# A change to a kernel

A Trainium2 kernel in Tile. Each change is traced through the code before it is run; then its result is given, and at the end why.

## The inputs

From the reference program:

~~~python
D_MODEL = 1024
BATCH = 1
SEQ = 1024
DEPTH = 1
MIX_WIDTH = D_MODEL
ATT_WIDTH = MIX_WIDTH // 2
GMLP_WIDTH = MIX_WIDTH - ATT_WIDTH
ATT_HEAD_DIM = 64
N_ATT_HEADS = ATT_WIDTH // ATT_HEAD_DIM
N_GMLP_GROUPS = 8
GMLP_GROUP_DIM = GMLP_WIDTH // N_GMLP_GROUPS
CHUNK = 128
Q_BLOCK = 128
D_FF = 2816
CONV_WIDTH = 3
EPS = 1e-6
Q_END = ATT_WIDTH
K_END = 2 * ATT_WIDTH
V_END = 3 * ATT_WIDTH
U_END = V_END + GMLP_WIDTH
G_END = U_END + GMLP_WIDTH
IN_COLS = G_END + N_ATT_HEADS
kernel_name = "fox_gmlp_convffn_hybrid"
_drawn_inputs = setup_inputs
def setup_inputs(seed: int = 0) -> dict:
    key = jax.random.key(seed)
    ks = jax.random.split(key, 16)
    f32 = jnp.float32
    x = jax.random.normal(ks[0], (BATCH, SEQ, D_MODEL), f32)
    norm_mix_g = 1.0 + 0.02 * jax.random.normal(ks[1], (DEPTH, D_MODEL), f32)
    w_in = jax.random.normal(ks[2], (DEPTH, D_MODEL, IN_COLS), f32) * D_MODEL ** -0.5
    b_forget = 2.0 + 0.5 * jax.random.normal(ks[3], (DEPTH, N_ATT_HEADS), f32)
    gmlp_norm_g = 1.0 + 0.02 * jax.random.normal(ks[4], (DEPTH, GMLP_WIDTH), f32)
    w_spatial = jax.random.normal(ks[5], (DEPTH, N_GMLP_GROUPS, CHUNK, CHUNK), f32) * CHUNK ** -0.5
    b_spatial = 1.0 + 0.1 * jax.random.normal(ks[6], (DEPTH, N_GMLP_GROUPS, CHUNK), f32)
    w_out = jax.random.normal(ks[7], (DEPTH, MIX_WIDTH, D_MODEL), f32) * MIX_WIDTH ** -0.5
    norm_ffn_g = 1.0 + 0.02 * jax.random.normal(ks[8], (DEPTH, D_MODEL), f32)
    w_up = jax.random.normal(ks[9], (DEPTH, D_MODEL, 2 * D_FF), f32) * D_MODEL ** -0.5
    conv_w = jax.random.normal(ks[10], (DEPTH, CONV_WIDTH, 2 * D_FF), f32) * CONV_WIDTH ** -0.5
    conv_b = 0.01 * jax.random.normal(ks[11], (DEPTH, 2 * D_FF), f32)
    w_down = jax.random.normal(ks[12], (DEPTH, D_FF, D_MODEL), f32) * D_FF ** -0.5
    norm_final_g = 1.0 + 0.02 * jax.random.normal(ks[13], (D_MODEL,), f32)
    return {"x": x, "norm_mix_g": norm_mix_g, "w_in": w_in, "b_forget": b_forget,
            "gmlp_norm_g": gmlp_norm_g, "w_spatial": w_spatial, "b_spatial": b_spatial,
            "w_out": w_out, "norm_ffn_g": norm_ffn_g, "w_up": w_up, "conv_w": conv_w,
            "conv_b": conv_b, "w_down": w_down, "norm_final_g": norm_final_g}
def setup_inputs(seed=0):
    import zlib
    import numpy as np
    out = dict(_drawn_inputs(seed))
    spreads = {}
    factors = {'norm_mix_g': 3.543,
     'gmlp_norm_g': 8.0,
     'norm_ffn_g': 4.552,
     'conv_b': 22.153,
     'norm_final_g': 7.537}
    for name, (base, spread) in spreads.items():
        noise = np.random.default_rng([zlib.crc32(name.encode()), seed]).standard_normal(out[name].shape)
        drawn = base * np.exp(spread * noise) if base else spread * noise
        out[name] = __import__('jax').numpy.asarray(drawn.astype(out[name].dtype))
    for name, factor in factors.items():
        out[name] = (out[name] * factor).astype(out[name].dtype)
    return out
~~~

## The kernel

This version passes the check below. Parts that the changes do not touch are left out, as marked.

~~~python
from contextlib import ExitStack
import concourse.bass as bass
import concourse.tile as tile
from concourse import mybir
from concourse.masks import make_identity
from concourse._compat import with_exitstack
F32 = mybir.dt.float32
F32R = mybir.dt.float32r
BF16 = mybir.dt.bfloat16
AF = mybir.ActivationFunctionType
ALU = mybir.AluOpType
AX = mybir.AxisListType
P = 128
EPS = 1e-6
BIG = 3.0e38
NFF = 22
WARM = 11
FILLS = {(-1, j): 1 for j in (5, 3, 2)} | {(h, s): 1 for h in range(6) for s in ((0, 2, 4) if h == 0 else (1, 4))}
FCFG = ("b", 4, 4)
C_G1, C_BS, C_CW = 0, 8, 16
C_CB = C_CW + 44 * 3
C_N = C_CB + 44
class Line:
    def __init__(self, eng, tc):
        self.eng, self.tc, self.on, self.last = eng, tc, False, None
# ... lines 26 to 31 left out
            def behind(*args, **kw):
                r = f(*args, **kw)
                after(self.tc, r, floor)
                return r
            return behind
        def call(*args, **kw):
            r = f(*args, **kw)
            if self.last is not None:
                after(self.tc, r, self.last)
            self.last = r
            return r
        return call
def after(tc, later, earlier):
    tc.add_manual_dep(later.ins, earlier.ins.name, mybir.DependencyInfo(
        mybir.DependencyClass.NoSync, mybir.DependencyReason.DATA), reason="order")
@with_exitstack
def block_kernel(ctx: ExitStack, tc: tile.TileContext, xT, xtok, wuv, wv0, wv1, wqk, cpk, bfv,
# ... lines 49 to 51 left out
    cst = ctx.enter_context(tc.tile_pool(name="cst", bufs=1))
    sml = ctx.enter_context(tc.tile_pool(name="sml", bufs=4))
    early = tc.alloc_tile_pool(name="early", bufs=1)
    raws = tc.alloc_tile_pool(name="raws", bufs=1, side="right")
    late = tc.alloc_tile_pool(name="late", bufs=1, side="right")
    drm = ctx.enter_context(tc.tile_pool(name="drm", bufs=1, space=bass.MemoryType.DRAM))
    FILL = FILLS
    FTAG, FB, BB = FCFG
    psa = tc.alloc_tile_pool(name="psa", bufs=4, space=bass.MemoryType.PSUM)
    uid = [0]
    def nm(s):
        uid[0] += 1
        return f"{s}_{uid[0]}"
    BUFS = {"x1": 2, "x2": 2, "t3": 1, "t2": 1, "t01": 1, "V": 4, "H": 4, "wy": 2, "gg": 2,
            "pt": 3, "G": 4, "A": 2, "whl": 4, "raw": 4}
    LATE = ("A", "G", "whl", "pt")
    def sb(tag, shape, dt=F32):
        return (raws if tag == "raw" else late if tag in LATE else early).tile(shape, dt, tag=tag, bufs=BUFS[tag], name=nm(tag))
    def bank():
        return psa.tile([P, 512], F32, tag="b", bufs=BB, name=nm("pb"))
    def fbank():
        return psa.tile([P, 512], F32, tag=FTAG, bufs=FB, name=nm("pf"))
    def sbank():
        return psa.tile([P, 512], F32, tag="s", name=nm("ps"))
    def f32(ap):
        return ap.bitcast(F32)
    cp = cst.tile([P, C_N], F32, name="cp")
    g1 = cst.tile([P, 8], F32, name="g1")
    act.dma_start(out=g1, in_=cpk[:, C_G1:C_G1 + 8])
    bs = cp[:, C_BS:C_BS + 8]
    eps = cst.tile([P, 1], F32, name="eps")
    one = cst.tile([P, 1], F32, name="one")
    lim = cst.tile([P, 1], F32, name="lim")
    dve.memset(eps, EPS)
    warm = sb("gg", [P, 512], BF16)
    dve.memset(warm, 0.0)
    act.activation(lim, eps, AF.Copy)
    wps = sbank()
    for _ in range(WARM):
# ... lines 91 to 93 left out
    ident = cst.tile([P, P], F32, name="ident")
    make_identity(nc, ident)
    maskb = cst.tile([P, P], BF16, name="maskb")
    pool.memset(maskb, 0.0)
    pool.affine_select(out=maskb, in_=maskb, pattern=[[-1, P]], compare_op=ALU.is_ge,
                       fill=BIG, base=0, channel_multiplier=1)
    pad = cst.tile([P, 17], F32, name="pad")
    dve.memset(pad, 0.0)
    zf = cst.tile([P, 8, 17], F32, name="zf")
    rstd1 = cst.tile([P, 8], F32, name="rstd1")
    ss1 = cst.tile([P, 8], F32, name="ss1")
    qd = drm.tile([8, 2, 64, 1024], F32, name="qd")
    kd = drm.tile([8, 2, 64, 1024], F32, name="kd")
    rbd = drm.tile([8, P], F32, name="rbd")
    ncr = drm.tile([8, 1024], F32, name="ncr")
    ncd = drm.tile([2, 8, 1024], F32, name="ncd")
    oned = drm.tile([2, 1024], F32, name="oned")
    vd = drm.tile([2, P, 4, 256], F32, name="vd")
    hpd = drm.tile([8, P, 1024], F32, name="hpd")
    h2d = drm.tile([8, P, 1024], F32, name="h2d")
    hx = drm.tile([NFF // 2, 8, P, 512], F32, name="hx")
    rsd = drm.tile([8, 8, P], F32, name="rsd")
    def split_w(src, hl, hi_eng="act", lo_eng="dve"):
        h, l = hl
        if hi_eng == "act":
            act.copy(h, src)
        elif hi_eng == "pool":
            pool.tensor_copy(h, src)
        else:
            dve.tensor_copy(h, src)
        eng = dve if lo_eng == "dve" else pool
        return eng.tensor_tensor(out=l, in0=src, in1=f32(h), op=ALU.subtract)
    gates = {}
    def behind(inst, key):
        if key in gates:
            after(tc, inst, gates[key])
    def xset(tags):
        return [sb(t, [P, 2, 2, 512], F32R) for t in tags]
    RAW = {n: [sb(t, [P, 2, 512]) for t in tags] for n, tags in (
        ("x21", ("V", "V")), ("x11", ("H", "H")), ("x22", ("x1", "x2")), ("x12", ("t3", "t2")))}
    XS = {n: xset(tags) for n, tags in (("B11", ("V", "V")), ("T2", ("H", "H")), ("B21", ("x1", "x2")))}
    def xs(n, hl, k):
        return XS[n][k // 2][:, hl, k % 2, :]
    def x2(n, hl, j):
        return XS[n][j][:, hl, :, :]
    def gk(k):
        return g1[:, k:k + 1]
    def xr(n, k):
        return RAW[n][k // 2][:, k % 2, :]
    def load_x(n, k, row, hf):
        sp.dma_start(out=xr(n, k), in_=xT[row * P:(row + 1) * P, hf * 512:hf * 512 + 512])
    lo, hi = slice(0, 512), slice(512, 1024)
    RTAG = ("wy", "wy", "whl", "whl", "whl", "whl")
    rn = [0]
    def ring(dt=F32R, n=512):
        rn[0] += 1
        return sb(RTAG[(rn[0] - 1) % 6], [P, 2, n], dt)
    def psq(tag):
        return psa.tile([P, 512], F32, tag="s" if tag in "ab" else "b", bufs=4, name=nm("q" + tag))
    def own(n, src, k, row):
        act.activation(xs(n, 0, k), src, AF.Copy, scale=gk(row))
        dve.scalar_tensor_tensor(out=xs(n, 1, k), in0=src, scalar=gk(row), in1=f32(xs(n, 0, k)),
                                 op0=ALU.mult, op1=ALU.subtract)
    def hl_of(n, j, src):
        act.copy(x2(n, 0, j), src)
        dve.tensor_tensor(out=x2(n, 1, j), in0=src, in1=f32(x2(n, 0, j)), op=ALU.subtract)
    tj = sb("G", [P, 2, 2, 512])
    tmp = [[sb("pt", [P, 2, 512]) for _ in range(3)], [sb("t01", [P, 2, 512]), tj[:, 0], tj[:, 1]]]
    ua = [sb("raw", [P, 2, 512]) for _ in range(4)]
    gb = []
    for k in range(4):
        load_x("x11", k, k, 0)
        sp.dma_start(out=ua[k][:, 0, :], in_=wuv[k, :, 0, :])
    sp.dma_start(out=cp, in_=cpk)
    for k in range(4):
        load_x("x21", k, 4 + k, 0)
        sp.dma_start(out=ua[k][:, 1, :], in_=wuv[k, :, 1, :])
    for k in range(4):
        load_x("x12", k, k, 1)
    for k in range(4):
        load_x("x22", k, 4 + k, 1)
    wl = sb("A", [P, 3, 2, 264])
    for k in range(3):
        sp.dma_start(out=wl[:, k], in_=wv0[k])
    wl3 = [sb("gg", [P, 264]) for _ in range(2)]
    for i in range(2):
        sp.dma_start(out=wl3[i], in_=wv0[3, :, i, :])
    for p_ in range(2):
        t = sb("G", [P, 2, 2, 512])
        for j in range(2):
            sp.dma_start(out=t[:, j], in_=wuv[2 * p_ + j, :, 2:4, :])
            gb.append(t[:, j])
    vgt = [sb("G", [P, 4, 512]) for _ in range(2)]
    ut = [sb("A", [P, 4, 512]) for _ in range(2)]
    def tsplit(src, gate=None, n=512, tag=None):
        w = sb(tag, [P, 2, n], F32R) if tag else ring(n=n)
        d = split_w(src, (w[:, 0], w[:, 1]))
        if gate:
            behind(d, gate)
        return w
    def tmul(banks, w, n, k, first, apart=False, ms_=range(4), own=True):
        ops = [(m, c) for m in ms_ for c in range(3)]
        for m, c in sorted(ops, key=lambda o: (o[1] > 0, o)) if apart else ops:
            ms = slice(m * P, (m + 1) * P)
            xi, wi = ((0, 0), (0, 1), (1, 0))[c]
            pe.matmul(banks[m], xs(n, xi, k)[:, ms], w[:, wi, :], start=(first and k == 0 and c == 0 and (own or m % 2 == 0)),
                      stop=(k == 3 and c == 2), skip_group_check=True)
    def tprod(banks, src, n, first):
        for k in range(4):
            tmul(banks, tsplit(src(k)), n, k, first)
    def gelu(t, tt):
        act.activation(t, t, AF.Gelu_apprx_tanh, scale=rstd1[:, tt:tt + 1])
    B = [bank() for _ in range(4)]
    S = [sbank() for _ in range(4)]
    act.on = dve.on = True
    for k in range(4):
        own("B11", xr("x11", k), k, k)
        tmul(B, tsplit(ua[k][:, 0, :]), "B11", k, True, apart=(k == 0))
    for k in range(4):
        own("B21", xr("x21", k), k, 4 + k)
        tmul(S, tsplit(ua[k][:, 1, :]), "B21", k, True)
    for m in range(4):
        act.copy(vgt[0][:, m, :], B[m])
    for j in range(2):
        dve.tensor_tensor(out=tmp[j][0], in0=RAW["x11"][j], in1=RAW["x12"][j], op=ALU.subtract)
    def half(banks):
        return [b[:, 0:264] for b in banks]
    def values_low(k):
        for i, n in ((0, "B11"), (1, "B21")):
            tmul(half(B), tsplit(wl[:, k, i, :] if k < 3 else wl3[i], n=264), n, k, i == 0)
    def keep(banks, hf):
        t = ring(F32).rearrange("p a (b c) -> p (a b) c", c=256)
        for m in range(4):
            act.copy(t[:, m, :], banks[m][:, 0:256])
            act.copy(zf[:, 4 * hf + m, 0:8], banks[m][:, 256:264])
        sp.dma_start(out=vd[hf], in_=t)
    def t2_of(j):
        t1, t2, t3 = tmp[j]
        for c in range(2):
            k = 2 * j + c
            act.activation(t3[:, c], xr("x22", k), AF.Copy, scale=gk(4 + k))
            dve.scalar_tensor_tensor(out=t2[:, c], in0=t1[:, c], scalar=gk(k), in1=t3[:, c],
                                     op0=ALU.mult, op1=ALU.add)
    values_low(0)
    t2_of(0)
    values_low(1)
    t2_of(1)
    hl_of("T2", 0, tmp[0][1])
    hl_of("T2", 1, tmp[1][1])
    values_low(2)
    for m in range(4):
        dve.tensor_tensor(out=ut[0][:, m, :], in0=S[m], in1=vgt[0][:, m, :], op=ALU.add)
    values_low(3)
    xq = sb("A", [P, 2, 1024])
    def squares(*tts):
        for tt in tts:
            t = xq[:, tt % 2, :]
            sp.dma_start(out=t, in_=xtok[tt * P:(tt + 1) * P, :])
            act.activation(t, t, AF.Square, accum_out=ss1[:, tt:tt + 1])
    s2 = []
    def sum23(k):
        a11, a21, a22 = ua[k][:, 0, :], gb[k][:, 0, :], gb[k][:, 1, :]
        s2.append(sb("gg", [P, 512]))
        dve.tensor_tensor(out=a11, in0=a21, in1=a11, op=ALU.add)
        dve.tensor_tensor(out=s2[k], in0=a11, in1=a22, op=ALU.add)
    def sum4(k):
        a12 = ua[k][:, 1, :]
        dve.tensor_tensor(out=a12, in0=s2[k], in1=a12, op=ALU.add)
    sum23(0)
    sum23(1)
    squares(0)
    tmul(S, tsplit(s2[0]), "T2", 0, True)
    tmul(S, tsplit(s2[1]), "T2", 1, True)
    squares(1, 2)
    for k in (2, 3):
        sum4(k - 2)
        sum23(k)
    for k in (2, 3):
        tmul(S, tsplit(s2[k]), "T2", k, True)
        squares(*((3,) if k == 2 else ()))
    keep(B, 0)
    squares(4)
    B, S = S, B
    for k in range(4):
        dve.scalar_tensor_tensor(out=xr("x12", k), in0=xr("x12", k), scalar=gk(k), in1=tmp[k // 2][2][:, k % 2],
                                 op0=ALU.mult, op1=ALU.subtract)
    XS["T3"] = xset(("x1", "x2"))
    for j in range(2):
        hl_of("T3", j, RAW["x12"][j])
        for k in (2 * j, 2 * j + 1):
            tmul(S, tsplit(ua[k][:, 0, :]), "T3", k, True)
        if j == 0:
            squares(5)
    for w in gb:
        dve.tensor_tensor(out=w[:, 0, :], in0=w[:, 0, :], in1=w[:, 1, :], op=ALU.add)
    XS["T1"] = xset(("H", "H"))
    for k in range(4):
        if k == 3:
            for m in range(4):
                dve.tensor_tensor(out=ut[1][:, m, :], in0=B[m], in1=vgt[0][:, m, :], op=ALU.subtract)
        own("T1", tmp[k // 2][0][:, k % 2], k, k)
        if k in (1, 2):
            squares(5 + k)
    for k in range(4):
        tmul(B, tsplit(gb[k][:, 0, :]), "T1", k, True)
    act.on = dve.on = False
    act.activation(rstd1, ss1, AF.Sqrt, bias=eps[:, 0:1], scale=1.0 / 1024)
    dve.reciprocal(rstd1, rstd1)
    rb = sb("t01", [P, 1024])
    act.dma_start(out=rbd.rearrange("a p -> p a"), in_=rstd1)
    sp.dma_start(out=rb, in_=rbd.rearrange("a b -> (a b)").unsqueeze(0).to_broadcast((P, 1024)))
    for m in range(4):
        gelu(ut[0][:, m, :], m)
    for m in range(4):
        dve.tensor_tensor(out=vgt[1][:, m, :], in0=ut[1][:, m, :], in1=S[m], op=ALU.add)
    for j in range(2):
        t2 = tmp[j][1]
        for c in range(2):
            k = 2 * j + c
            dve.scalar_tensor_tensor(out=t2[:, c], in0=xr("x21", k), scalar=gk(4 + k), in1=t2[:, c],
                                     op0=ALU.mult, op1=ALU.subtract)
    XS["T4"] = xset(("V", "V"))
    for j in range(2):
        hl_of("T4", j, tmp[j][1])
    tprod(S, lambda k: gb[k][:, 1, :], "T4", False)
    XS["B22"] = xset(("t3", "t2"))
    for j in range(2):
        hl_of("B22", j, tmp[j][2])
    sum4(2)
    sum4(3)
    wh = []
    for ks in (range(3), (3,)):
        t = sb("G", [P, len(ks), 2, 264])
        for j, k in enumerate(ks):
            sp.dma_start(out=t[:, j], in_=wv0[k])
            wh.append(t[:, j])
    for m in range(4):
        dve.tensor_tensor(out=vgt[1][:, m, :], in0=vgt[1][:, m, :], in1=B[m], op=ALU.subtract)
    tprod(B, lambda k: ua[k][:, 1, :], "B22", False)
    for m in range(4):
        gelu(vgt[1][:, m, :], 4 + m)
        dve.tensor_tensor(out=vgt[0][:, m, :], in0=ut[1][:, m, :], in1=S[m], op=ALU.add)
        gelu(vgt[0][:, m, :], m)
    def product(ps, w, n, first):
        c = 0
        for k in range(4):
            ks = slice(k * P, (k + 1) * P)
            for wi, xi in ((0, 0), (0, 1), (1, 0)):
                pe.matmul(ps, w[:, wi, ks], xs(n, xi, k), start=(first and c == 0), stop=(c == 11),
                          skip_group_check=True)
                c += 1
    class Weights:
        def __init__(self, i):
            self.a, self.b = sb("raw", [P, 2, 512]), sb("raw", [P, 2, 512])
            sp.dma_start(out=self.a, in_=wqk[i, :, 2:4, :])
            sp.dma_start(out=self.b, in_=wqk[i, :, 0:2, :])
            self.w = {}
            self.src = {"A11": self.a[:, 0, :], "A12": self.a[:, 1, :], "A22": self.b[:, 1, :]}
        def split(self, *names):
            for n in names:
                self.w[n] = tsplit(self.src[n])
        def sums(self):
            a11, a21, a22 = self.a[:, 0, :], self.b[:, 0, :], self.b[:, 1, :]
            s2_ = sb("gg", [P, 512])
            pool.tensor_tensor(out=a11, in0=a21, in1=a11, op=ALU.add)
            pool.tensor_tensor(out=s2_, in0=a11, in1=a22, op=ALU.add)
            pool.tensor_tensor(out=a21, in0=a21, in1=a22, op=ALU.add)
            self.src.update({"S3": a11, "S2": s2_, "S1": a21})
        def last_sum(self):
            a12 = self.a[:, 1, :]
            pool.tensor_tensor(out=a12, in0=self.src["S2"], in1=a12, op=ALU.add)
            self.src["S4"] = a12
    gms = cst.tile([P, 64], F32, name="gms")
    def gate_part(hf, t):
        sq = sb("pt", [P, 2, 512])
        act.activation(sq, vgt[hf][:, t:t + 2, :], AF.Square)
        r = gms[:, hf * 32 + t * 8:hf * 32 + t * 8 + 16]
        dve.tensor_reduce(out=r, in_=sq.rearrange("p t (g d) -> p (t g) d", d=64), axis=AX.X, op=ALU.add)
    def gate_norm():
        act.activation(gms, gms, AF.Sqrt, bias=eps[:, 0:1], scale=1.0 / 64)
        dve.reciprocal(gms, gms)
        for hf in (1, 0):
            for t in (0, 2):
                v3 = vgt[hf][:, t:t + 2, :].rearrange("p t (g d) -> p (t g) d", d=64)
                r = gms[:, hf * 32 + t * 8:hf * 32 + t * 8 + 16]
                dve.tensor_tensor(out=v3, in0=v3, in1=r.unsqueeze(2).to_broadcast((P, 16, 64)), op=ALU.mult)
    gate_part(1, 0)
    gate_part(1, 2)
    S = [bank() for _ in range(4)]
    def values_high(k):
        t = wh[k]
        pool.tensor_tensor(out=t[:, 1, :], in0=t[:, 0, :], in1=t[:, 1, :], op=ALU.add)
        tmul(half(S), tsplit(t[:, 0, :], n=264), "T3", k, True)
        tmul(half(S), tsplit(t[:, 1, :], n=264), "B22", k, False)
    values_high(0)
    values_high(1)
    W = [Weights(0)]
    W[0].split("A11")
    values_high(2)
    W[0].split("A12")
    W[0].sums()
    W[0].last_sum()
    values_high(3)
    keep(S, 1)
    for m in range(4):
        dve.tensor_tensor(out=ut[1][:, m, :], in0=B[m], in1=ut[1][:, m, :], op=ALU.subtract)
        gelu(ut[1][:, m, :], 4 + m)
    gate_part(0, 0)
    gate_part(0, 2)
    gate_norm()
    xu = {}
    def q1(i, tag):
        qa = psq(tag)
        xu[i] = sb("pt", [P, 2, 512])
        product(qa, W[i].w["A11"], "B11", True)
        act.copy(xu[i][:, 0, :], qa)
        return qa
    qa = q1(0, "a")
    q2 = psq("a")
    product(q2, W[0].w["A12"], "B21", True)
    def forget():
        c = sb("gg", [P, 512])
        r = sb("gg", [P, 512], F32R)
        bfb = c[:, 136:144]
        tri, ones = r[:, 0:P], r[:, P:2 * P]
        sp.dma_start(out=bfb, in_=bfv.to_broadcast((P, 8)))
        one128 = one[:, 0:1].to_broadcast((P, P))
        act.copy(ones, one128)
        sp.dma_start(out=oned.rearrange("s (t p) -> (s t) p", p=P), in_=f32(ones[0:16, :]))
        dve.scalar_tensor_tensor(out=tri, in0=maskb, scalar=0.0, in1=ident, op0=ALU.is_gt, op1=ALU.add)
        return c, r
    def forget_sums(c, r):
        bfb, z, e = c[:, 136:144], c[:, 144:208], c[:, 208:272]
        tri, ones, lh, ll = r[:, 0:P], r[:, P:2 * P], r[:, 256:320], r[:, 320:384]
        v3 = lambda t: t.rearrange("p (h t) -> p h t", h=8)
        dve.tensor_tensor(out=v3(z), in0=zf[:, :, 0:8].rearrange("p t h -> p h t"),
                          in1=rstd1.unsqueeze(1).to_broadcast((P, 8, 8)), op=ALU.mult)
        dve.tensor_tensor(out=v3(z), in0=v3(z), in1=bfb.unsqueeze(2).to_broadcast((P, 8, 8)), op=ALU.add)
        dve.scalar_tensor_tensor(out=e, in0=z, scalar=-1.0, in1=z, op0=ALU.mult, op1=ALU.max)
        act.activation(e, e, AF.Exp, scale=-1.0)
        x = act.activation(e, e, AF.Ln, bias=one[:, 0:1])
        after(tc, act.activation(pad[:, 0:1], eps, AF.Exp), x)
        dve.tensor_scalar(out=z, in0=z, scalar1=-1.0, scalar2=0.0, op0=ALU.mult, op1=ALU.max)
        dve.tensor_tensor(out=z, in0=z, in1=e, op=ALU.add)
        dve.tensor_copy(lh, z)
        dve.tensor_tensor(out=ll, in0=z, in1=f32(lh), op=ALU.subtract)
        yield
        ps = bank()
        for o, m in ((64, tri), (128, ones)):
            pe.matmul(ps[:, o:o + 64], m, lh, start=True, stop=False)
            pe.matmul(ps[:, o:o + 64], m, ll, start=False, stop=True)
        whole, run = v3(ps[:, 128:192]), v3(e)
        dve.memset(run[:, :, 0:1], 0.0)
        for tt in range(1, 8):
            dve.tensor_tensor(out=run[:, :, tt:tt + 1], in0=run[:, :, tt - 1:tt], in1=whole[:, :, tt - 1:tt], op=ALU.add)
        dve.tensor_tensor(out=v3(z), in0=v3(ps[:, 64:128]), in1=run, op=ALU.add)
        yield
        pe.transpose(ps[0:64, 192:320], z, ident)
        rows = c[0:64, 272:400]
        act.activation(rows, ps[0:64, 192:320], AF.Copy, scale=-1.0)
        sp.dma_start(out=ncr.rearrange("h (t p) -> (h t) p", p=P), in_=rows)
        yield
    fg = forget()
    tq, tk = sb("G", [P, 2, 1024]), sb("G", [P, 2, 1024])
    def emit(t, dst, i, scale, parts):
        for o in parts:
            dve.scalar_tensor_tensor(out=t[:, 1, o], in0=t[:, 1, o], scalar=scale, in1=rb[:, o],
                                     op0=ALU.mult, op1=ALU.mult)
            act.copy(t[:, 0, o].bitcast(F32R), t[:, 1, o])
            dve.tensor_tensor(out=t[:, 1, o], in0=t[:, 1, o], in1=t[:, 0, o], op=ALU.subtract)
            for j in range(2):
                sp.dma_start(out=dst[2 * i + j].rearrange("s d t -> d s t")[:, :, o], in_=t[j * 64:(j + 1) * 64, :, o])
    def nxt_of(i):
        if i == 3:
            while True:
                yield None
        w = Weights(i + 1)
        W.append(w)
        yield None
        w.split("A11")
        yield q1(i + 1, "a")
        w.sums()
        w.split("S2", "S3", "A12")
        w.last_sum()
        yield None
        yield None
    def qk_step(i, qa, nxt):
        w, t = W[i], xu[i]
        x1, u2 = t[:, 0, :], t[:, 1, :]
        qb = psq("b")
        product(qb, w.w["S2"], "T2", True)
        next(nxt)
        dve.tensor_tensor(out=u2, in0=qb, in1=x1, op=ALU.subtract)
        qc = psq("c")
        product(qc, w.w["S3"], "T3", True)
        dve.tensor_tensor(out=tk[:, 1, hi], in0=u2, in1=qc, op=ALU.add)
        w.split("S1")
        if i > 0:
            product(qa, w.w["A12"], "B21", False)
            act.copy(tq[:, 1, lo], qa)
        else:
            dve.tensor_tensor(out=tq[:, 1, lo], in0=q2, in1=x1, op=ALU.add)
        emit(tq, qd, i, -0.125, (lo,))
        w.split("A22")
        qd_ = psq("d")
        product(qd_, w.w["S1"], "T1", True)
        d = dve.tensor_tensor(out=tk[:, 1, hi], in0=tk[:, 1, hi], in1=qd_, op=ALU.subtract)
        if i == 3:
            gates["keys"] = d
        if i == 0:
            next(fsum)
        elif i == 2:
            gate_gain(1)
        product(qc, w.w["A22"], "T4", False)
        dve.tensor_tensor(out=tk[:, 1, lo], in0=u2, in1=qc, op=ALU.add)
        if i < 3:
            emit(tk, kd, i, 1.0, (lo, hi))
        qa = next(nxt)
        w.split("S4")
        next(nxt)
        product(qd_, w.w["S4"], "B22", False)
        if i == 0:
            next(fsum)
        d = dve.tensor_tensor(out=tq[:, 1, hi], in0=qd_, in1=u2, op=ALU.subtract)
        if i == 3:
            gates["queries"] = d
            emit(tk, kd, i, 1.0, (lo, hi))
        emit(tq, qd, i, -0.125, (hi,))
        return qa
    gg = []
    def gate_gain(hf):
        if not gg:
            gg.append(sb("gg", [P, 512]))
            sp.dma_start(out=gg[0], in_=ggain.to_broadcast((P, 512)))
        for t in (0, 2):
            v = vgt[hf][:, t:t + 2, :]
            behind(dve.tensor_tensor(out=v, in0=v, in1=gg[0].unsqueeze(1).to_broadcast((P, 2, 512)), op=ALU.mult), "queries")
    W[0].split("S2", "S3")
    fsum = forget_sums(*fg)
# ... lines 533 to 536 left out
    for k in range(4):
        t = sb("raw", [P, 2, 256])
        sp.dma_start(out=t, in_=wv1[k])
        wvr.append(t)
    w0 = [tsplit(wvr[k].rearrange("p a b -> p (a b)"), "keys" if k < 2 else "queries", tag="whl") for k in range(4)]
    gate_gain(0)
    vgs = [sb("H", [P, 2, 2, 8, 64], F32R) for _ in range(4)]
    def gate_split(hf):
        for c in range(4):
            src = vgt[hf][:, :, c * P:(c + 1) * P].rearrange("p t (g d) -> p g t d", g=2)
            h = vgs[c][:, 0, :, hf * 4:hf * 4 + 4, :]
            l = vgs[c][:, 1, :, hf * 4:hf * 4 + 4, :]
            act.copy(h, src)
            x = dve.tensor_tensor(out=l, in0=src, in1=f32(h), op=ALU.subtract)
            if hf and c > 1:
                behind(x, "keys")
# ... lines 553 to 555 left out
    V = []
    def evac_v(tt, hf, ps):
        v = V[tt // 2][:, tt % 2, 4 * hf:4 * hf + 4]
        p3 = ps.rearrange("p (h d) -> p h d", h=4)
        x = act.activation(v[:, :, 0, :], p3, AF.Copy, scale=rstd1[:, tt:tt + 1])
        def low():
            dve.scalar_tensor_tensor(out=v[:, :, 1, :], in0=p3, scalar=rstd1[:, tt:tt + 1],
                                     in1=f32(v[:, :, 0, :]), op0=ALU.mult, op1=ALU.subtract)
            return x
        return low
    def kept(hf):
        t = sb("G" if hf else "wy", [P, 4, 256])
        sp.dma_start(out=t, in_=vd[hf])
        for j in range(4):
            if j % 2 == 0:
                V.append(sb("V", [P, 2, 8, 2, 64], F32R))
            x = evac_v(4 * hf + j, 0, t[:, j, :])()
        return x
# ... lines 574 to 576 left out
    def seq(m):
        if order:
            after(tc, m, order[0])
        order[:] = [m]
    queued = []
    def sg_load(hf):
        wrs = []
        for kp in range(2):
            wr = sb("raw", [P, 2, 512])
            queued[:] = [sp.dma_start(out=wr, in_=wos[hf, kp])]
            after(tc, queued[0], loads[0])
            wrs += [wr[:, 0, :], wr[:, 1, :]]
        return wrs
    splits = []
    def sg_split(wr, hi="act"):
        w = sb("whl", [P, 2, 512], F32R)
        splits[:] = [split_w(wr, (w[:, 0], w[:, 1]), hi, "pool")]
        return w
    def spatial_weights():
        wr = sb("pt", [P, 8, P])
        sp.dma_start(out=wr, in_=wsp)
        pool.affine_select(out=wr, in_=wr, pattern=[[0, 8], [1, P]], compare_op=ALU.is_ge,
                           fill=0.0, base=0, channel_multiplier=-1)
        ws = [sb("wy", [P, 8, P], F32R) for _ in range(2)]
        split_w(wr, ws)
        return ws
    def spatial():
        act.on = dve.on = True
        for m in range(3):
            evac_v(4 + m, 1, VH[m])()
        vlow = evac_v(7, 1, VH[3])
        tmp = [sb("pt", [P, 4, 256]) for _ in range(2)]
        for g in range(8):
            c, j = g // 2, g % 2
# ... lines 611 to 613 left out
            m = pe.matmul(ps, ws[1][:, g, :], vgs[c][:, 0, j], start=False, stop=True)
            v3 = lambda t: t.rearrange("p (t d) -> p t d", d=64)
            u = [ut[hf][:, :, g * 64:(g + 1) * 64] for hf in range(2)]
            dve.scalar_tensor_tensor(out=u[0], in0=v3(ps[:, 0:256]), scalar=bs[:, g:g + 1], in1=u[0],
                                     op0=ALU.add, op1=ALU.mult)
            t = tmp[g // 4][:, g % 4, :]
            def second():
                act.activation(t, ps[:, 256:512], AF.Identity, bias=bs[:, g:g + 1])
                x = pool.tensor_tensor(out=u[1], in0=v3(t), in1=u[1], op=ALU.mult)
                after(tc, x, splits[0])
            if g < 7:
# ... lines 625 to 629 left out
    def turn_sg(hf, c, ps):
        if hf == 0:
            sgT[c] = sb("G", [P, 2, 1024], F32R)
        for t in range(4):
            seq(pe.transpose(ps[:, t * P:(t + 1) * P], ut[hf][:, t, c * P:(c + 1) * P], ident))
        return ps
    def sg_o(hf):
        return slice(hf * 512, hf * 512 + 512)
    def sg_hi(hf, c, ps):
        act.copy(sgT[c][:, 0, sg_o(hf)], ps)
    def sg_lo(hf, c, ps):
        dve.tensor_tensor(out=sgT[c][:, 1, sg_o(hf)], in0=ps, in1=f32(sgT[c][:, 0, sg_o(hf)]), op=ALU.subtract)
    idr = sb("t01", [P, 1024])
# ... lines 643 to 649 left out
    S = [sbank() for _ in range(4)]
    def vbank(tt):
        return S[tt // 2][:, tt % 2 * 256:tt % 2 * 256 + 256]
    VH, VL = [vbank(4 + m) for m in range(4)], [vbank(m) for m in range(4)]
    a1 = [w0[k][:, :, 0:256] for k in range(4)]
    for k in range(4):
        tmul(VH, a1[k], "T3", k, True, own=False)
    for k in range(4):
        tmul(VL, a1[k], "B11", k, True, own=False)
    for k in range(4):
        pool.tensor_tensor(out=wvr[k][:, 1, :], in0=wvr[k][:, 0, :], in1=wvr[k][:, 1, :], op=ALU.add)
# ... lines 661 to 663 left out
    def head_loads(h):
# ... lines 665 to 676 left out
        rows[h] = sml.tile([P, 8], F32, tag="rs", name=nm("rs"))
    head_loads(0)
    for k in range(4):
        tmul(VL, w0[k][:, :, 256:512], "B21", k, False)
    kept(1)
    ws = spatial_weights()
    for m in range(4):
        evac_v(m, 1, VL[m])()
    a12 = [tsplit(wvr[k][:, 1, :], n=256, tag="whl") for k in range(4)]
    for k in range(2):
        tmul(VH, a12[k], "B22", k, False)
    for m in range(4):
        for k in (2, 3):
            tmul(VH, a12[k], "B22", k, False, ms_=(m,))
    whs, wrs = [], sg_load(0)
    for s in range(2):
        after(tc, sp.dma_start(out=ncd[s].rearrange("h (t p) -> (h t) p", p=P), in_=sums[1 + s]), queued[0])
# ... lines 694 to 708 left out
    TTAG = [("gg", "gg"), ("wy", "wy"), ("t2", "H"), ("t3", "H")]
    exs = []
    def row_tail(h):
        p, hh, rs = h // 2, h % 2, rows[h]
        ptr = bank()
        rt = idr[0:8, 640 + P * hh:640 + P * (hh + 1)]
        seq(pe.transpose(ptr[0:8, 0:P], rs, ident))
        act.copy(rt, ptr[0:8, 0:P])
        act.dma_start(out=rsd[h], in_=rt)
        sp.dma_start(out=attF[p][hh * 64:hh * 64 + 64, 1, :],
                     in_=rsd[h].rearrange("a b -> (a b)").unsqueeze(0).to_broadcast((64, 1024)))
    def pair_half(p, o):
        if attT[p] is None:
            attT[p] = sb("A" if p < 2 else "G", [P, 2, 1024], F32R)
        f, t = attF[p], attT[p]
        if p < 3:
            pool.tensor_tensor(out=f[:, 0, o], in0=f[:, 0, o], in1=f[:, 1, o], op=ALU.mult)
            pool.tensor_copy(t[:, 0, o], f[:, 0, o])
            pool.tensor_tensor(out=t[:, 1, o], in0=f[:, 0, o], in1=f32(t[:, 0, o]), op=ALU.subtract)
        else:
            dve.tensor_tensor(out=f[:, 0, o], in0=f[:, 0, o], in1=f[:, 1, o], op=ALU.mult)
            act.copy(t[:, 0, o], f[:, 0, o])
            dve.tensor_tensor(out=t[:, 1, o], in0=f[:, 0, o], in1=f32(t[:, 0, o]), op=ALU.subtract)
    psa.release()
    psa = tc.alloc_tile_pool(name="psb", bufs=4, space=bass.MemoryType.PSUM, reuse_waits="tile")
    def place():
        return psa.tile([P, 1024], F32, tag="L", bufs=2, name=nm("pl"))
# ... lines 736 to 738 left out
    def logits_mm(h, j, ps):
        A, B, A2, B2 = abs_[h][:, 0, :], abs_[h][:, 1, :], a2s[0:66, h % 2, :], b2s[0:66, h % 2, :]
        n = (j + 1) * P
        qs = slice(j * P, (j + 1) * P)
        for c in range(0, n, 512):
            e = min(n, c + 512)
            seq(pe.matmul(ps[:, c:e], A[:, qs], B[:, c:e], start=True, stop=False))
            seq(pe.matmul(ps[:, c:e], A2[:, qs], B2[:, c:e], start=False, stop=True))
        return ps
    def logits_min(h, j, ps):
# ... lines 749 to 754 left out
        mn = sml.tile([P, 1], F32, tag="mn", name=nm("mn"))
        m = dve.tensor_tensor_reduce(out=places[h, i][jj], in0=ps[:, 0:n], in1=msk[:, 1024 - n:1024], scale=1.0,
                                     scalar=lim[:, 0:1], op0=ALU.add, op1=ALU.min, accum_out=mn)
        if h and j == 6:
# ... lines 759 to 762 left out
    def logits_exp(h, j, mn):
        t = places[h, j // 2][j % 2]
        exs.append(act.activation(t, t, AF.Exp, bias=mn, scale=-1.0, accum_out=rows[h][:, j:j + 1]))
        return exs[-1]
    def logits(h, j):
        logits_exp(h, j, logits_min(h, j, logits_mm(h, j, place())))
# ... lines 769 to 802 left out
                attF[p] = sb("H", [P, 2, 1024])
# ... lines 804 to 814 left out
                hs = sb("raw", [P, 512])
# ... lines 816 to 831 left out
            wr = sb("raw", [P, 1024])
# ... lines 833 to 836 left out
                t = sb("G", [P, 2, 1024], F32R)
# ... lines 838 to 843 left out
    STEPS = [[(h, i, 2 * c) for i in (3, 2, 1, 0) for c in range(i + 1)] for h in range(8)]
    STEPS = [s[n:n + 2] for s in STEPS for n in range(0, 10, 2)]
    NEXT = (((7,), ()), ((6,), ()), ((5,), (4,)), ((3,), (2,)), ((1,), (0,)))
    def fill(key):
        for _ in range(FILL.get(key, 0)):
            next(filler, None)
# ... lines 850 to 865 left out
    act.on = dve.on = False
# ... lines 867 to 873 left out
    for n, step in enumerate(STEPS):
# ... lines 875 to 894 left out
            attF[h // 2] = sb("H", [P, 2, 1024])
        if s == (1 if h < 7 else 2):
            recips[h] = dve.reciprocal(rows[h], rows[h])
        out_copy = None
        for c, (g, pt, js) in enumerate(zip(step, now, NEXT[s])):
# ... lines 900 to 910 left out
    for o in (slice(512, 1024), slice(0, 512)):
        pair_half(3, o)
    after(tc, act.activation(pad[:, 0:1], eps, AF.Sqrt), last_copy)
    ss2 = cst.tile([P, 8], F32, name="ss2")
    early.release()
    psa.release()
    psa = tc.alloc_tile_pool(name="psc", bufs=4, space=bass.MemoryType.PSUM, reuse_waits="tile")
    upl = tc.alloc_tile_pool(name="upl", bufs=1, reuse_waits="tile")
    xtp = tc.alloc_tile_pool(name="xtp", bufs=1, reuse_waits="tile")
    g2b = xtp.tile([P, 1024], F32, name="g2b")
    sp.dma_start(out=g2b, in_=g2r.to_broadcast((P, 1024)))
    XB = {}
    def xb_tile(pool_, n):
        XB[n] = pool_.tile([P, 2, 4, 512], F32R, tag="x" + n, bufs=1, name="x" + n)
    for n in ("B11", "B21", "T2", "T3"):
        xb_tile(upl, n)
    def ut_(pool_, tag, shape, dt, bufs):
        return pool_.tile(shape, dt, tag=tag, bufs=bufs, name=nm(tag))
    xt = {n: xtp.tile([P, 4, 512], F32, tag="xt" + n, name="xt" + n) for n in ("B11", "B21", "B22")}
    AHEAD = 2
    split_of = {}
    def upw_a(i):
        wr = sb("raw", [P, 2, 512])
# ... lines 934 to 937 left out
        def split(names):
            for n in names:
                t = ut_(upl, "wha", [P, 2, 512], F32R, 4)
                split_of[n] = split_w(wr[:, ("A11", "A12").index(n), :], (t[:, 0], t[:, 1]))
                behind(split_of[n], "sums" if i < AHEAD else "hg")
                out[n] = t
            return out
# ... lines 945 to 947 left out
        wr = sb("raw", [P, 2, 512])
# ... lines 949 to 962 left out
        def split(names):
            for n in names:
                t = ut_(upr, "whb", [P, 2, 512], F32R, 6)
                behind(split_w(src[n], (t[:, 0], t[:, 1])), "sums")
                out[n] = t
            return out
# ... lines 969 to 972 left out
    def wmm(tt, hf, ps, ks_):
        ts_ = slice(tt * P, (tt + 1) * P)
        for k in ks_:
            w = wo[k][hf]
            pe.matmul(ps, attT[k][:, 0, ts_], w[:, 0, :], start=(k == 0), stop=False)
            pe.matmul(ps, attT[k][:, 0, ts_], w[:, 1, :], start=False, stop=False)
            pe.matmul(ps, attT[k][:, 1, ts_], w[:, 0, :], start=False, stop=(k == 3))
    def hload(tt):
        h2[tt] = sb("pt", [P, 1024])
        sp.dma_start(out=h2[tt], in_=hpd[tt])
    def hadd(tt, hf, ps):
        o = slice(hf * 512, hf * 512 + 512)
        x = dve.tensor_tensor(out=h2[tt][:, o], in0=ps, in1=h2[tt][:, o], op=ALU.add)
        if tt == 5:
            after(tc, x, normed[1])
    def norm2(tt):
        xn[tt] = ut_(xtp, "xn", [P, 1024], F32, 2)
        r = ss2[:, tt:tt + 1]
        act.activation(xn[tt], h2[tt], AF.Square, accum_out=r)
        act.activation(r, r, AF.Sqrt, bias=eps[:, 0:1], scale=1.0 / 1024)
        dve.reciprocal(r, r)
        normed[tt] = dve.scalar_tensor_tensor(out=xn[tt], in0=h2[tt], scalar=r, in1=g2b, op0=ALU.mult, op1=ALU.mult)
        sp.dma_start(out=h2d[tt], in_=h2[tt])
    def lo_of(n, c, src):
        dve.tensor_tensor(out=XB[n][:, 1, :, c], in0=src, in1=f32(XB[n][:, 0, :, c]), op=ALU.subtract)
    def hl_of(n, c, src):
        act.copy(XB[n][:, 0, :, c], src)
        lo_of(n, c, src)
    def flip(tt):
# ... lines 1002 to 1009 left out
        if tt < 4:
            for n, p3 in (("B11", pp[0]), ("B21", pp[1])):
                hl_of(n, c, p3)
            for n, p3 in (("B11", pp[0]), ("B21", pp[1])):
                act.copy(xt[n][:, :, c], p3)
            return
        b11, b21, b22 = (xt[n][:, :, c] for n in ("B11", "B21", "B22"))
        t3 = ut_(xtp, "t3", [P, 4, P], F32, 1)
        t2 = ut_(xtp, "t2", [P, 4, P], F32, 1)
        act.copy(b22, pp[1])
        dve.tensor_tensor(out=b11, in0=b11, in1=pp[0], op=ALU.subtract)
        dve.tensor_tensor(out=t3, in0=b22, in1=pp[0], op=ALU.subtract)
        d = dve.tensor_tensor(out=t2, in0=b22, in1=b11, op=ALU.add)
        hl_of("T2", c, t2)
        hl_of("T3", c, t3)
        dve.tensor_tensor(out=b21, in0=t2, in1=b21, op=ALU.subtract)
        return d
    WA = [upw_a(i) for i in range(AHEAD)]
    W = [WA[0][1](("A11", "A12"))]
# ... lines 1029 to 1034 left out
    WB = [upw_b(0, W[0], True), upw_b(1, W[1], True)]
# ... lines 1036 to 1051 left out
    upr = tc.alloc_tile_pool(name="upr", bufs=1, side="right", reuse_waits="tile")
    for n in ("T1", "T4", "B22"):
        xb_tile(upr, n)
    def product(ps, w, xb, first, last):
        n = 0
        for k in range(4):
            ks = slice(k * P, (k + 1) * P)
            for wi, xi in ((0, 0), (0, 1), (1, 0)):
                pe.matmul(ps, w[:, wi, ks], xb[:, xi, k, :], start=(first and n == 0), stop=(n == 11),
                          skip_group_check=True)
                n += 1
    def psq(tag):
        return psa.tile([P, 512], F32, tag="b" if tag in "ab" else "s", bufs=4, name=nm("q" + tag))
# ... lines 1065 to 1074 left out
    def late_sum(n, src):
        for j in range(2):
            k = slice(2 * j, 2 * j + 2)
            act.copy(XB[n][:, 0, k, :], xt[src][:, k, :])
            dve.tensor_tensor(out=XB[n][:, 1, k, :], in0=xt[src][:, k, :], in1=f32(XB[n][:, 0, k, :]), op=ALU.subtract)
    late_sum("T1", "B11")
    WB[0](("S1",))
    late_sum("T4", "B21")
    late_sum("B22", "B22")
    HID = [None] * NFF
    def up_a(i, w):
        qa = psq("a")
        x1 = ut_(pst_[0], "u", [P, 512], F32, 5)
        ha = ut_(pst_[0], "h", [P, 1024], F32, 3)
        product(qa, w["A11"], XB["B11"], True, True)
        act.copy(x1, qa)
        return qa, x1, ha
    def up_a2(i, w, st):
        qa, x1, ha = st
        product(qa, w["A12"], XB["B21"], False, True)
        act.copy(ha[:, 0:512], qa)
    def conv(h, c, ch):
        w = [cp[:, C_CW + ch * 3 + t:C_CW + ch * 3 + t + 1] for t in range(3)]
        act.activation(c, h, AF.Identity, bias=cp[:, C_CB + ch:C_CB + ch + 1], scale=w[2])
        dve.scalar_tensor_tensor(out=c[:, 1:1024], in0=h[:, 0:1023], scalar=w[1], in1=c[:, 1:1024],
                                 op0=ALU.mult, op1=ALU.add)
        dve.scalar_tensor_tensor(out=c[:, 2:1024], in0=h[:, 0:1022], scalar=w[0], in1=c[:, 2:1024],
                                 op0=ALU.mult, op1=ALU.add)
    LATE = 2
    pend = []
# ... lines 1105 to 1117 left out
            def last(m):
                after(tc, dve.tensor_tensor(out=o0, in0=e0, in1=o0, op=ALU.add), m)
                sp.dma_start(out=hx[p_, 6], in_=o0)
# ... lines 1121 to 1123 left out
    def pair_sums(p_, e, o):
        def sums(d):
            s = [ut_(pst_[0], "hs", [P, 512], F32, 3) for _ in range(4)]
            m = dve.tensor_tensor(out=s[0], in0=e[:, 512:1024], in1=o[:, 512:1024], op=ALU.add)
            if d is not None:
                after(tc, m, d)
            dve.tensor_tensor(out=s[1], in0=s[0], in1=e[:, 0:512], op=ALU.add)
            dve.tensor_tensor(out=s[2], in0=e[:, 0:512], in1=e[:, 512:1024], op=ALU.add)
            dve.tensor_tensor(out=s[3], in0=s[1], in1=o[:, 0:512], op=ALU.add)
            for j in range(4):
                sp.dma_start(out=hx[p_, 3 + j], in_=s[j])
        pend.append(sums)
    def up_b(i, w, st, early_a2, nxt, fin):
# ... lines 1137 to 1151 left out
        qd_ = psq("d")
        product(qd_, w["S1"], XB["T1"], True, True)
        hg = ut_(pp, "h", [P, 1024], F32, 3)
        dm = dve.tensor_tensor(out=hg[:, 512:1024], in0=u3, in1=qd_, op=ALU.subtract)
        if i == 1:
            gates["hg"], mult = dm, fin()
        product(qc, w["A22"], XB["T4"], False, True)
        d = dve.tensor_tensor(out=hg[:, 0:512], in0=u2, in1=qc, op=ALU.subtract)
        if i >= 5:
# ... lines 1161 to 1166 left out
        if ahead_:
            product(qd_, w["S4"], XB["B22"], False, True)
        st = next(nxt)
        if i == 1:
            after(tc, mult, split_of["A11"])
        cg = ut_(pp, "cg", [P, 1024], F32, 1)
        conv(hg, cg, NFF + i)
        next(nxt)
        act.activation(cg, cg, AF.Silu)
        if not ahead_:
            product(qd_, w["S4"], XB["B22"], False, True)
        dve.tensor_tensor(out=ha[:, 512:1024], in0=qd_, in1=u2, op=ALU.subtract)
        next(nxt)
        def fin():
            ca = ut_(pp, "ca", [P, 1024], F32, 3)
            conv(ha, ca, i)
            m = dve.tensor_tensor(out=ca, in0=ca, in1=cg, op=ALU.mult)
            HID[i] = ca
            if tail:
# ... lines 1186 to 1203 left out
    pst_ = [tc.alloc_tile_pool(name="pst", bufs=1, reuse_waits="tile")]
    def waited(i):
        x1 = ut_(pst_[0], "u", [P, 512], F32, 5)
        ha = ut_(pst_[0], "h", [P, 1024], F32, 3)
        act.copy(x1, ahead[2 * i])
        dve.tensor_tensor(out=ha[:, 0:512], in0=ahead[2 * i + 1], in1=x1, op=ALU.add)
        return None, x1, ha
    st = waited(0)
    WB[0](("A22", "S4"))
    def nxt_of(i):
# ... lines 1214 to 1216 left out
        if i + 1 < AHEAD:
            w, wb = W[i + 1], WB[i + 1]
            wa = lambda names: None
        else:
            w, wa = upw_a(i + 1)
# ... lines 1222 to 1240 left out
    dn = tc.alloc_tile_pool(name="dn", bufs=1, reuse_waits="tile")
    NP = NFF // 2
    gfb = dn.tile([P, 1024], F32, name="gfb")
    ssf = dn.tile([P, 8, 2], F32, name="ssf")
    banks = [psa.tile([P, 512], F32, tag="b" if j < 4 else "s", bufs=4, name="k%d" % j) for j in range(8)]
    RING = {"xr": (upl, "sg", 4), "xh": (upl, "wha", 4), "wh": (upr, "whb", 6)}
    def dt_(tag, shape, dt):
        p_, t, n = RING[tag]
        return ut_(p_, t, shape, dt, n)
    wd, big = [], []
    for p_, n in ((upl, "B11"), (upl, "T2"), (upl, "B21"), (upl, "T3"), (upr, "T1"), (upr, "T4"), (upr, "B22")):
        t = ut_(p_, "x" + n, [P, 2, 4, 512], F32, 1)
        for j in range(2):
            (wd if len(wd) < NP else big).append(t[:, j])
    y = [None] * 8
    XI = {"A11": 0, "A12": 1, "A22": 2, "S1": 3, "S2": 4, "S3": 5, "S4": 6}
    def wload(p_, b):
        sp.dma_start(out=wd[p_][:, b, :], in_=wdn[(2 * p_ + b // 2) * P:(2 * p_ + b // 2 + 1) * P, (b % 2) * 512:(b % 2) * 512 + 512])
    def dprod(xn_, wsrc, bk, first, wb=None, tail=1):
        def prep(p_):
            xr = dt_("xr", [P, 512], F32)
            sp.dma_start(out=xr, in_=hx[p_, XI[xn_]])
            if wb is not None:
                wload(p_, wb)
            xh = dt_("xh", [P, 2, 512], F32R)
            split_w(xr, (xh[:, 0], xh[:, 1]))
            src = wsrc(p_)
            wh = dt_("wh", [P, 2, 512], F32R)
            split_w(src, (wh[:, 0], wh[:, 1]))
            return xh, wh
        def step(m, p_, xh, wh):
            ms = slice(m * P, (m + 1) * P)
            for n, (xi, wi) in enumerate(((0, 0), (0, 1), (1, 0))):
                pe.matmul(banks[bk + m], xh[:, xi, ms], wh[:, wi, :], start=(first and p_ == 0 and n == 0),
                          stop=(p_ == NP - 1 and n == 2), skip_group_check=True)
# ... lines 1276 to 1283 left out
    def blk(b):
        return lambda p_: wd[p_][:, b, :]
    def t1(p_):
        d = wd[p_]
        dve.tensor_tensor(out=d[:, 0, :], in0=d[:, 0, :], in1=d[:, 1, :], op=ALU.subtract)
        return d[:, 0, :]
    def t2(p_):
        d = wd[p_]
        dve.tensor_tensor(out=d[:, 0, :], in0=d[:, 3, :], in1=d[:, 0, :], op=ALU.add)
        return d[:, 0, :]
    def t3(p_):
        d = wd[p_]
        dve.tensor_tensor(out=d[:, 1, :], in0=d[:, 3, :], in1=d[:, 1, :], op=ALU.subtract)
        return d[:, 1, :]
    def t4(p_):
        d = wd[p_]
        dve.tensor_tensor(out=d[:, 2, :], in0=d[:, 0, :], in1=d[:, 2, :], op=ALU.subtract)
        return d[:, 2, :]
# ... lines 1302 to 1308 left out
    for tt in range(8):
        y[tt] = dn.tile([P, 1024], F32, name="y%d" % tt)
# ... lines 1311 to 1320 left out
    for m in range(4):
        dve.tensor_tensor(out=x3[m], in0=x3[m], in1=banks[4 + m], op=ALU.subtract)
        dve.tensor_tensor(out=y[m][:, hi], in0=banks[4 + m], in1=y[m][:, hi], op=ALU.add)
        dve.tensor_tensor(out=y[4 + m][:, hi], in0=y[4 + m][:, hi], in1=x3[m], op=ALU.add)
    dprod("S2", t2, 0, True)
    def finish(tt, done):
        j = 0 if done is lo else 1
        b, r = ssf[:, tt, j:j + 1], ssf[:, tt, 1 - j:2 - j]
        act.activation(r, r, AF.Sqrt, bias=b, scale=1.0 / 1024)
        dve.reciprocal(r, r)
        todo = lo if done is hi else hi
        if tt != 6:
            act.activation(y[tt][:, done], y[tt][:, done], AF.Copy, scale=r)
        dve.scalar_tensor_tensor(out=y[tt][:, todo], in0=y[tt][:, todo], scalar=r, in1=gfb[:, todo],
                                 op0=ALU.mult, op1=ALU.mult)
        if tt == 6:
            dve.tensor_scalar(out=y[tt][:, done], in0=y[tt][:, done], scalar1=r, scalar2=None, op0=ALU.mult)
        sp.dma_start(out=out[tt * P:(tt + 1) * P, :], in_=y[tt])
    def gain(tt, half):
        dve.tensor_tensor(out=y[tt][:, half], in0=y[tt][:, half], in1=gfb[:, half], op=ALU.mult)
        b = ssf[:, tt, 0 if half is lo else 1:1 if half is lo else 2]
        dve.tensor_scalar(out=b, in0=b, scalar1=1.0 / 1024, scalar2=EPS, op0=ALU.mult, op1=ALU.add)
    for m in range(4):
        dve.tensor_tensor(out=u2[m], in0=banks[m], in1=x1[m], op=ALU.subtract)
# ... lines 1345 to 1348 left out
        dve.tensor_tensor(out=y[4 + m][:, lo], in0=y[4 + m][:, lo], in1=u2[m], op=ALU.add)
    dprod("S3", t3, 4, True)
    for m in range(4):
        dve.tensor_tensor(out=u2[m], in0=u2[m], in1=banks[4 + m], op=ALU.subtract)
# ... lines 1353 to 1365 left out
def layouts(inp):
# ... lines 1367 to 1377 left out
    cb = g["conv_b"][0].reshape(44, P).T
    col = lambda v: v.reshape(8, P).T
    cpk = np.concatenate([col(g["norm_mix_g"][0]), g["b_spatial"][0].T, cw, cb], axis=1)
    w_out = g["w_out"][0]
# ... lines 1382 to 1389 left out
def kernel(**inputs):
# ... lines 1391 to 1395 left out
    args = {n: nc.dram_tensor(n, a.shape, mybir.dt.from_np(a.dtype), kind="ExternalInput").ap()
            for n, a in arrays.items()}
    args["out"] = nc.dram_tensor("out", (1024, 1024), F32, kind="ExternalOutput").ap()
# ... lines 1399 to 1403 left out
~~~

## The check

Each version is built for the chip and then run in the instruction-level simulator with its race detector on. The run must end, and the outputs must be finite and agree with the reference within bounds. A version can fail by a data race, a semaphore race, a deadlock, NaN or inf, wrong values, a read of memory that it has not written, or a refusal by the build. The simulator fills memory that was never written with NaN and refuses most reads of bytes that still belong to an earlier tile. Tile gives a tile its slot at its first write; tiles of one tag take their slots in the order in which the code first writes them, while other ready work may be reordered; a deadlock over slots is found when the kernel is built.

## Change 1, to the kernel above

~~~diff
--- before.py
+++ after.py
@@ -286,7 +286,7 @@
             squares(5)
     for w in gb:
         dve.tensor_tensor(out=w[:, 0, :], in0=w[:, 0, :], in1=w[:, 1, :], op=ALU.add)
-    XS["T1"] = xset(("H", "H"))
+    XS["T1"], mid = xset(("H", "H")), sb("t3", [P, 4, 512])
     for k in range(4):
         if k == 3:
             for m in range(4):
@@ -296,29 +296,27 @@
             squares(5 + k)
     for k in range(4):
         tmul(B, tsplit(gb[k][:, 0, :]), "T1", k, True)
+        if k == 1:
+            act.activation(rstd1, ss1, AF.Sqrt, bias=eps[:, 0:1], scale=1.0 / 1024)
+            dve.reciprocal(rstd1, rstd1)
+    for m in range(4):
+        gelu(ut[0][:, m, :], m)
+    for k in range(4):
+        t2 = tmp[k // 2][1][:, k % 2]
+        dve.scalar_tensor_tensor(out=t2, in0=xr("x21", k), scalar=gk(4 + k), in1=t2, op0=ALU.mult, op1=ALU.subtract)
+    for m in range(4):
+        dve.tensor_tensor(out=mid[:, m, :], in0=ut[1][:, m, :], in1=S[m], op=ALU.add)
+    XS["T4"] = xset(("V", "V"))
+    for j in range(2):
+        hl_of("T4", j, tmp[j][1])
+        for k in (2 * j, 2 * j + 1):
+            tmul(S, tsplit(gb[k][:, 1, :]), "T4", k, False)
     act.on = dve.on = False
-    act.activation(rstd1, ss1, AF.Sqrt, bias=eps[:, 0:1], scale=1.0 / 1024)
-    dve.reciprocal(rstd1, rstd1)
     rb = sb("t01", [P, 1024])
     act.dma_start(out=rbd.rearrange("a p -> p a"), in_=rstd1)
     sp.dma_start(out=rb, in_=rbd.rearrange("a b -> (a b)").unsqueeze(0).to_broadcast((P, 1024)))
-    for m in range(4):
-        gelu(ut[0][:, m, :], m)
-    for m in range(4):
-        dve.tensor_tensor(out=vgt[1][:, m, :], in0=ut[1][:, m, :], in1=S[m], op=ALU.add)
-    for j in range(2):
-        t2 = tmp[j][1]
-        for c in range(2):
-            k = 2 * j + c
-            dve.scalar_tensor_tensor(out=t2[:, c], in0=xr("x21", k), scalar=gk(4 + k), in1=t2[:, c],
-                                     op0=ALU.mult, op1=ALU.subtract)
-    XS["T4"] = xset(("V", "V"))
-    for j in range(2):
-        hl_of("T4", j, tmp[j][1])
-    tprod(S, lambda k: gb[k][:, 1, :], "T4", False)
     XS["B22"] = xset(("t3", "t2"))
-    for j in range(2):
-        hl_of("B22", j, tmp[j][2])
+    hl_of("B22", 1, tmp[1][2])
     sum4(2)
     sum4(3)
     wh = []
@@ -328,7 +326,8 @@
             sp.dma_start(out=t[:, j], in_=wv0[k])
             wh.append(t[:, j])
     for m in range(4):
-        dve.tensor_tensor(out=vgt[1][:, m, :], in0=vgt[1][:, m, :], in1=B[m], op=ALU.subtract)
+        dve.tensor_tensor(out=vgt[1][:, m, :], in0=mid[:, m, :], in1=B[m], op=ALU.subtract)
+    hl_of("B22", 0, tmp[0][2])
     tprod(B, lambda k: ua[k][:, 1, :], "B22", False)
     for m in range(4):
         gelu(vgt[1][:, m, :], 4 + m)
~~~

### Trace

1. The diff, hunk by hunk.
 - Hunk 1 adds `mid = sb("t3", [P, 4, 512])`, F32, in pool `early`, tag `t3` (one slot).
 - Hunk 2 puts the Sqrt and reciprocal on `rstd1` inside the T1 loop after k == 1. The gelus on `ut[0]`, the `t2` updates, `mid` = `ut[1]` + `S`, and the T4 tiles, splits and matmuls all move before `act.on = dve.on = False`. The write `vgt[1]` = `ut[1]` + `S` disappears. `hl_of("B22", 0, ...)` leaves its place.
 - Hunk 3 makes `vgt[1]` = `mid` - `B`, now the first write of `vgt[1]`. `hl_of("B22", 0, tmp[0][2])` follows it, before the B22 matmuls.

2. Tag `t3`, size and order. Its first tiles are `RAW["x12"][0]` ([P,2,512], 4 KiB per partition), now `mid` (4*512*4 = 8192 B), then `XS["B22"][0]` ([P,2,2,512], 8192 B). The slot was already 8192 B, so no space is added. Is x12[0] dead when `mid` is first written? Its readers are `dve.tensor_tensor(out=tmp[j][0], in0=RAW["x11"][j], in1=RAW["x12"][j], ...)`, the in-place update, and `hl_of("T3", j, RAW["x12"][j])`. All precede the T1 block in code, and on both chained engines. Is `mid` dead when B22[0] is first written? Its last readers are the four `vgt[1]` subtractions, and `hl_of("B22", 0, ...)` comes after them. First writes run x12[0], `mid`, B22[0], matching the code. Leaving `hl_of("B22", 0, ...)` at its old place would have made a cycle; the move closes that.

3. Tag `t2`. `hl_of("B22", 1, tmp[1][2])` writes the second B22 tile, whose slot was x12[1]'s, last read by `hl_of("T3", 1, ...)`. It does not read `mid`. Closed.

4. Does `rstd1` see all eight sums? The calls are squares(0), (1,2), (3), (4), (5) at j == 0 of the T3 loop, then `squares(5 + k)` for k = 1, 2, hence 6 and 7. All stand in the `own("T1", ...)` loop or earlier, before the T1 product loop holding the Sqrt. Every column of `ss1` is written. The reciprocal precedes the gelus, which read `rstd1`, and Tile orders ACT to DVE to ACT by semaphores. `rbd` is filled from `rstd1` after it.

5. PSUM accumulation. After `B, S = S, B`, `S` holds T3 and `B` receives T1.
 - T1's k = 0 matmul with c = 0 sets start on `B`; the previous contents were read by `ut[1]` = `B` - `vgt[0]` at k == 3 of the own loop, earlier.
 - `mid` reads `S` after T3's stop at k == 3 and before T4's first write. T4 has first=False for k = 0..3, so it adds to T3.
 - `vgt[1]` = `mid` - `B` is (`ut[1]` + T3) - T1, the same as the removed pair gave.
 - B22 writes `B` only after that read, in code. Tile orders the PE write behind the DVE read.
 Each DVE operation has one PSUM input (`S[m]` or `B[m]`) and one SBUF input, which the Trainium skill's PSUM page permits: at most one tensor input from PSUM. The add and subtract also start on partition 0 throughout.

6. T4's operands. For k = 0..3 the update uses `tmp[k // 2][1][:, k % 2]`, so k = 0, 1 are both halves of tmp[0][1] and k = 2, 3 both halves of tmp[1][1]. All four come before `hl_of("T4", 0, ...)`. T2's split of the old value was issued much earlier on the same chains. T4[j] feeds `xs("T4", ., k)` with k // 2 = j: k = 0, 1 after j = 0, and k = 2, 3 after j = 1. No tile is read before it is written.

7. Tag `V`, four slots: x21 twice, B11 twice, then T4 twice. T4[0] takes the slot of x21[0], whose last reader is the update with k = 1; x21[1] ends with k = 3. Both updates precede T4's first ACT copy in code. B11 stays live for `values_high` and later users.

8. Tag `G`, four slots. Tiles in first-write order before: `gb` pair 0, pair 1, `tj`, `vgt[0]` (the exact interleave does not matter here), then `vgt[1]`, then the two `wh` tiles. Now the DMA writes of the two `wh` tiles come before the first write of `vgt[1]`. Could `vgt[1]` be starved?
 - `tj` is free after `hl_of("B22", 1, tmp[1][2])`.
 - `gb` pair 0 is free after the T4 splits with k = 0, 1.
 - Pair 1 is free after k = 2, 3.
 Three slots serve three tiles, beside `vgt[0]`. None of the three releases depends on `vgt[1]`. The `wh` tiles are not released until `values_high`, but nothing needs that earlier. The next G tiles, `tq` and `tk`, wait for the `wh` tiles, as four live G tiles preceded them before too.

9. Could the forced order deadlock? With `on` set, each call is chained to the previous one on its engine.
 - ACT: T1 split copies 0, 1, Sqrt, copies 2, 3, four gelus, T4 high copies and T4 ring copies.
 - DVE: T1 low halves 0, 1, reciprocal, lows 2, 3, four `t2` updates, four `mid` adds, then T4 lows.
 A gelu waits for the reciprocal, which waits for Sqrt, earlier in both chains. T4's high copy waits for the `t2` updates; these read x21, tmp and `gk(4 + k)`. The `mid` adds wait for T3's matmuls, whose splits are earlier. T4 ring copies reuse ring slots freed by T1 matmuls, whose inputs are already in order. No edge goes back. A write of `vgt[1]` in this stretch would have waited on `tj`, released only by the later B22 copy; using `mid` avoids that wait.

10. After `on` is cleared. The printed part of `Line` shows a `floor` edge; the deciding lines of `__getattr__` are left out. An edge behind the last chained instruction adds no cycle, since nothing in the chain needs a later instruction: B22, `wh` and `rb` are consumed afterwards.

11. Tags `t01` and `pt`. `rb` takes the slot of tmp[1][0], whose last reader is `own("T1", ...)` at k = 3. tmp[0][2] lives longer now, to `hl_of("B22", 0, ...)`. The next `pt` tiles are `sq` in `gate_part`, after it in code; nothing before it needs a `pt` slot.

12. `ut[0]` gets its gelu earlier. It is complete since `values_low(3)`, and none of the moved lines reads its former value: `mid` and `vgt[0]` use `ut[1]`. The arithmetic is unchanged.

13. Weighing. No fault was followed to a failure. The riskiest new access is `mid` in the single `t3` slot between x12[0] and B22[0]; it is closed by `hl_of("B22", 0, tmp[0][2])` standing after the four reads of `mid`. The second risk, the changed G order, closes on three releases independent of `vgt[1]`. The forecast is a pass, with a small remainder for the unseen `Line` lines and slot scheduling.

Verdict before the run: it passes the check (chance of passing: 88 in 100).

### Result

The version passed the check. It also gave the right result on a Trainium2 chip.

## Why change 1 passed

A near version deadlocked:

~~~text
DeadlockException: Deadlock detected!
Tile raw_107_973 (needed by I-975, InstDMACopy from kernel.py::347) is waiting for a slot of tag 'raw' of pool 'raws' (bufs=4); all of that tag's slots are held by raw_22_144, raw_23_145, raw_24_146, raw_25_147.
Tile G_91_818 (needed by I-819, InstDMACopy from kernel.py::327) is waiting for a slot of tag 'G' of pool 'late' (bufs=4); all of that tag's slots are held by G_17_139, G_29_181, G_30_184, G_31_187.
Tile H_77_650 (needed by I-737, InstTensorTensor from kernel.py::38) is waiting for a slot of tag 'H' of pool 'early' (bufs=4); all of that tag's slots are held by H_13_135, H_14_136, H_75_648, H_76_649.
[cut]
~~~

From that version to this one:

~~~diff
--- before.py
+++ after.py
@@ -287,5 +287,5 @@
     for w in gb:
         dve.tensor_tensor(out=w[:, 0, :], in0=w[:, 0, :], in1=w[:, 1, :], op=ALU.add)
-    XS["T1"], mid = xset(("H", "H")), sb("H", [P, 4, 512])
+    XS["T1"], mid = xset(("H", "H")), sb("t3", [P, 4, 512])
     for k in range(4):
         if k == 3:
@@ -317,6 +317,5 @@
     sp.dma_start(out=rb, in_=rbd.rearrange("a b -> (a b)").unsqueeze(0).to_broadcast((P, 1024)))
     XS["B22"] = xset(("t3", "t2"))
-    for j in range(2):
-        hl_of("B22", j, tmp[j][2])
+    hl_of("B22", 1, tmp[1][2])
     sum4(2)
     sum4(3)
@@ -329,4 +328,5 @@
     for m in range(4):
         dve.tensor_tensor(out=vgt[1][:, m, :], in0=mid[:, m, :], in1=B[m], op=ALU.subtract)
+    hl_of("B22", 0, tmp[0][2])
     tprod(B, lambda k: ua[k][:, 1, :], "B22", False)
     for m in range(4):
~~~

The easiest place to break was the slot for `mid`, whose adds sit in the forced DVE order before T4's splits. With `on` set, `if self.last is not None: after(self.tc, r, self.last)` lets nothing later on DVE overtake a stalled add.

In the near version `mid` was `sb("H", ...)`. Counting the printed `nm` calls, H_13 and H_14 are T2, H_75 and H_76 are T1, and H_77 is `mid`. T2 and T1 are still needed by `qk_step`'s products, whose weights come from `raw`. Those slots were held by raw_22 to raw_25, the four `ua`, read again by the B22 splits after `mid`. raw_107 is likely a weight tile of `Weights(0)`, and G_91 likely the first `wh` tile. G_17 (`tj`), G_29 and G_30 (`gb`) stayed held because T4's splits stand behind `mid`.

`sb("t3", [P, 4, 512])` removes this: the single slot's earlier tile, `RAW["x12"][0]`, was last read by `hl_of("T3", 0, ...)`, earlier in both chains. The next tile, B22[0], is first written by `hl_of("B22", 0, tmp[0][2])`, after the four reads of `mid`. The rule is first writes in code order, from the check text, and no slot while all of the tag's slots are held, from the message.

The trace in hindsight. Step 2 decided it, with step 9 for the forced order: the `t3` slot is dead before `mid` and its next tile follows the last reads of `mid`. Step 7 is false in "B11 stays live for `values_high`": `values_high` multiplies by T3 and B22; B11 is kept for `q1` and the `VL` matmuls. Three slips change no conclusion. Step 8 lists `tj` before `vgt[0]`, but the copies into `vgt[0]` stand before `t2_of(1)`, the first write of `tj`. Step 9 says that T4's ring copies reuse slots freed by T1 matmuls; counting the `ring` calls over the six slots, the first two follow T3's k = 2 and 3 and only the last two follow T1's. Step 9 also names only `tj` as the wait of an early `vgt[1]`; a `gb` slot would have served too, but the T4 splits that free it would stand behind that write. Step 2's "would have made a cycle" is unproved: at the old place chaining is off and no printed edge closes a cycle; that variant is not run. Step 10 rested on the left-out part of `__getattr__`; the pass settles that no build deadlock arose there, and also settles the changed order of `G` tiles in step 8.

To carry over. When a new temporary of a one-slot tag is written inside a forced engine order, check that its tag's earlier tile has its last reader before that write, and that the tag's next tile is first written after the temporary's last read.
